# A change to a kernel

A Trainium2 kernel in raw Bass. Each change is traced through the code before it is run; then its result is given, and at the end why.

## The inputs

From the reference program:

~~~python
D_MODEL = 1024
BATCH = 1
SEQ = 256
DEPTH = 2
MIX_WIDTH = D_MODEL // 4
HEAD_DIM = 64
N_BRANCH = 4
A_WIDTH = MIX_WIDTH
A_GROUPS = A_WIDTH // HEAD_DIM
A_GROUP_DIM = A_WIDTH // A_GROUPS
A_CHUNK = 128
B_HEADS = MIX_WIDTH // HEAD_DIM
B_HEAD_DIM = HEAD_DIM
B_ROT_DIM = B_HEAD_DIM // 4
MOBA_BLOCK = 256
MOBA_TOPK = 3
MOBA_QBLK = 32
C_WIDTH = MIX_WIDTH
CONV_WIDTH = 3
D_HEADS = MIX_WIDTH // HEAD_DIM
D_NOPE = 64
D_ROPE = 32
D_V = 64
D_Q_LORA = 192
D_KV_LORA = 128
MLA_QBLK = 128
D_FF = 4 * D_MODEL
ROPE_THETA = 500000.0
NORM_EPS = 1e-6
SPLIT_SIZES = (A_WIDTH, A_WIDTH,
               B_HEADS * B_HEAD_DIM, B_HEADS * B_HEAD_DIM, B_HEADS * B_HEAD_DIM,
               C_WIDTH, C_WIDTH, C_WIDTH,
               D_Q_LORA, D_KV_LORA, D_ROPE,
               N_BRANCH * D_MODEL)
IN_COLS = (2 * A_WIDTH + 3 * B_HEADS * B_HEAD_DIM + 3 * C_WIDTH
           + D_Q_LORA + D_KV_LORA + D_ROPE + N_BRANCH * D_MODEL)
F32 = jnp.float32
def setup_inputs(seed: int = 0) -> dict:
    key = jax.random.key(seed)
    ks = jax.random.split(key, 20)
    L = DEPTH
    def nrm(k, shape, fan_in):
        return jax.random.normal(k, shape, F32) * (fan_in ** -0.5)
    def gain(k, shape):
        return 1.0 + 0.05 * jax.random.normal(k, shape, F32)
    return {
        'x': jax.random.normal(ks[0], (BATCH, SEQ, D_MODEL), F32),
        'g_pre_mix': gain(ks[1], (L, D_MODEL)),
        'w_in': nrm(ks[2], (L, D_MODEL, IN_COLS), D_MODEL),
        'a_ln_g': gain(ks[3], (L, A_WIDTH)),
        'a_ln_b': 0.02 * jax.random.normal(ks[4], (L, A_WIDTH), F32),
        'a_w_s': nrm(ks[5], (L, A_GROUPS, A_CHUNK, A_CHUNK), A_CHUNK),
        'a_b_s': gain(ks[6], (L, A_GROUPS, A_CHUNK)),
        'c_w_conv': nrm(ks[7], (L, CONV_WIDTH, C_WIDTH), CONV_WIDTH),
        'd_q_norm_g': gain(ks[8], (L, D_Q_LORA)),
        'd_w_uq': nrm(ks[9], (L, D_Q_LORA, D_HEADS, D_NOPE + D_ROPE), D_Q_LORA),
        'd_kv_norm_g': gain(ks[10], (L, D_KV_LORA)),
        'd_w_ukv': nrm(ks[11], (L, D_KV_LORA, D_HEADS, D_NOPE + D_V), D_KV_LORA),
        'w_branch': nrm(ks[12], (L, N_BRANCH, MIX_WIDTH, D_MODEL), MIX_WIDTH),
        'w_out': nrm(ks[13], (L, D_MODEL, D_MODEL), D_MODEL),
        'g_post_mix': gain(ks[14], (L, D_MODEL)),
        'g_pre_mlp': gain(ks[15], (L, D_MODEL)),
        'w_mlp_in': nrm(ks[16], (L, D_MODEL, D_FF), D_MODEL),
        'w_mlp_out': nrm(ks[17], (L, D_FF, D_MODEL), D_FF),
        'g_post_mlp': gain(ks[18], (L, D_MODEL)),
    }
def setup_inputs(seed=0):
    import zlib
    import numpy as np
    out = dict(_drawn_inputs(seed))
    spreads = {}
    factors = {'a_ln_g': 3.367, 'a_ln_b': 8.0, 'd_q_norm_g': 8.0, 'd_kv_norm_g': 4.335, 'a_b_s': 2.882}
    for name, (base, spread) in spreads.items():
        noise = np.random.default_rng([zlib.crc32(name.encode()), seed]).standard_normal(out[name].shape)
        drawn = base * np.exp(spread * noise) if base else spread * noise
        out[name] = __import__('jax').numpy.asarray(drawn.astype(out[name].dtype))
    for name, factor in factors.items():
        out[name] = (out[name] * factor).astype(out[name].dtype)
    return out
~~~

## The kernel

This version passes the check below. Parts that the changes do not touch are left out, as marked.

~~~python
from contextlib import ExitStack
import concourse.bass as bass
from concourse import mybir
F32 = mybir.dt.float32
F32R = mybir.dt.float32r
ALU = mybir.AluOpType
ACT = mybir.ActivationFunctionType
P = 128
NORM_EPS = 1e-6
LN_EPS = 1e-5
GELU_CUBE = 0.044715
GELU_SCALE = 0.7978845608028654
B_ROT = 16
D_NOPE, D_ROPE, D_V = 64, 32, 64
Q_LORA, KV_LORA = 192, 128
MASKED = -3.0e38
def hybrid_trunk(nc: bass.Bass, x_in: bass.AP, g_pre_mix: bass.AP, w_in: bass.AP, a_ln_g: bass.AP,
# ... lines 18 to 22 left out
    L, D, _ = w_in.shape
    S = x_in.shape[1]
    T = S // P
    KT = D // P
# ... lines 27 to 29 left out
    HEADS, HD = MIX // 64, 64
# ... lines 31 to 33 left out
    QK = D_NOPE + D_ROPE
# ... lines 35 to 40 left out
    C_D, C_FEAT, C_GATE, C_BRANCH, C_OUT, C_MLP = 4, 8, 12, 28, 32, 36
# ... lines 42 to 50 left out
    with ExitStack() as ctx:
        def sb(name, shape, dt=F32):
            return ctx.enter_context(nc.sbuf_tensor(name, shape, dt))[:]
        def sem(name):
            return ctx.enter_context(nc.semaphore(name))
        psum = ctx.enter_context(nc.psum_tensor("banks", [P, 8, 512], F32))[:]
# ... lines 57 to 61 left out
        xT_hi = xT_both[:, :, 0, :]
        xT_lo = xT_both[:, :, 1, :]
        brT_hi = sb("brT_hi", [P, NB * FT, S], F32R)
        brT_lo = sb("brT_lo", [P, NB * FT, S], F32R)
        gain_pre = sb("gain_pre", [P, D])
# ... lines 67 to 70 left out
        xn = rows.rearrange("p (t d) -> p t d", t=T)
# ... lines 72 to 102 left out
        kTD = sb("kTD", [P, HEADS, S])
# ... lines 104 to 110 left out
        tables = sb("tables", [P, T, 2 * (B_ROT // 2 + D_ROPE // 2)])
        ident = sb("ident", [P, P])
# ... lines 113 to 118 left out
        rstd = sb("rstd", [P, 4])
# ... lines 120 to 123 left out
        ln_mv = sb("ln_mv", [P, T, 2])
        ln_ms = sb("ln_ms", [P, T])
        ln_rstd = sb("ln_rstd", [P, T])
# ... lines 127 to 136 stand in the diff
        lo_ready = sem("lo_ready")
        chunk_used = sem("chunk_used")
        x_landed = [sem(f"x_landed{i}") for i in range(2 * T)]
        tables_landed = sem("tables_landed")
# ... lines 141 to 148 stand in the diff
        consts_ready = sem("consts_ready")
        x_updated = sem("x_updated")
        ss_ready = sem("ss_ready")
        ms_ready = sem("ms_ready")
        rstd_ready = sem("rstd_ready")
        xn_ready = sem("xn_ready")
        y_scaled = sem("y_scaled")
        xT_psum = sem("xT_psum")
        xT_hi_ready = sem("xT_hi_ready")
        xT_lo_ready = sem("xT_lo_ready")
        proj0_psum = sem("proj0_psum")
# ... lines 160 to 237 left out
        w_uq_padded = sem("w_uq_padded")
        SQUARES = [(0, "x", 0, 0)]
        for l in range(L):
# ... lines 241 to 246 stand in the diff
        UNITS += [(i, t, h) for t in range(T) for i in range(2, NB) for h in range(2)]
        FREES_CHUNK = [UNITS.index(u) for u in ((0, 1, 1), (1, 1, 1), (2, 1, 1), (3, 1, 1))]
        UNIT_PSUM = [n for n in range(len(UNITS)) if n not in FREES_CHUNK]
# ... lines 250 to 262 left out
        def shape_of(c):
            if c < C_D or C_GATE <= c < C_BRANCH:
                return 4, 512
            if c < C_FEAT:
                return 2, D_IN
            if c < C_BRANCH:
                return KT, 256
            if c < C_MLP:
                return 2, D
            return (KT, FFC) if c < C_IN2 or (c % 2 == 0 and c < CHUNKS - 3) else (2, D)
# ... lines 273 to 277 left out
        def part_of(c, h):
            return 2 * c + h - len([n for n in ONE_LOAD if n < c])
# ... lines 280 to 283 left out
        def raw_of(q):
            return early[q - EARLY[0]] if q in EARLY else raw[:, in_ring(q) % RAW, :]
        def landed(l, q, i=0):
            if q in EARLY:
                return early_landed[q - EARLY[0]], 16 * (l + 1)
            r = in_ring(q)
            return raw_landed[r % RAW], 16 * (l * ROUNDS + i * (8 // RAW) + r // RAW + 1)
# ... lines 291 to 293 left out
        def both(c):
            return view(w_hi, c), view(w_lo, c)
        def nth(l, per_layer, i):
            return l * per_layer + i + 1
        def used(l, c):
            return nth(l, CHUNKS, c) + RING
        def split_done(l, c, i=0):
# ... lines 301 to 306 stand in the diff
            return slice(h * (D // 2), (h + 1) * (D // 2))
        def apart(eng):
            eng.sem_inc(wait_passed, 1)
        block = ctx.enter_context(nc.Block())
        @block.sync
        def _(sp):
            def load(l, c, src, i=0):
                k, n = shape_of(c)
                m = k // halves(c)
                for h in range(halves(c)):
# ... lines 317 to 322 stand in the diff
                        apart(sp)
                    dst = raw_of(q)[:, 0:m * n].rearrange("p (k n) -> p k n", k=m)
# ... lines 325 to 330 stand in the diff
                for c in range(C_D):
# ... lines 332 to 338 stand in the diff
                    (vec_rows[0:6, :], c_w_conv[l].rearrange("k (f p) -> (k f) p", p=P)),
                    (vec_rows[6:7, :], d_q_norm_g[l, 0:P].unsqueeze(0)),
                    (vec_rows[7:8, 0:Q_LORA - P], d_q_norm_g[l, P:Q_LORA].unsqueeze(0)),
# ... lines 342 to 349 left out
                for g in range(A_GROUPS):
                    half = 64 * (g % 2)
                    side.append((bias_s[half:half + 64, g // 2, :], a_b_s[l, g].partition_broadcast(64)))
# ... lines 353 to 358 stand in the diff
                for c in range(C_FEAT, C_GATE):
                    col = COL_C + 256 * (c - C_FEAT) if c < C_GATE - 1 else 0
                    load(l, c, w_in_v[l, :, :, col:col + 256])
                sp.wait_ge(xn_ready, nth(l, 8, row_half(0, 1, 1)))
                sp.dma_start(gain_pre, g_pre_mlp[l].partition_broadcast(P)).then_inc(gain_pre_landed, 16)
                sp.dma_start(gain_post, g_post_mix[l].partition_broadcast(P)).then_inc(gain_post_landed, 16)
                for c in range(C_GATE, C_BRANCH):
                    g, kh = (c - C_GATE) // 2, (c - C_GATE) % 2
                    col = COL_GATE + 512 * g
                    load(l, c, w_in_v[l, :, 4 * kh:4 * kh + 4, col:col + 512])
# ... lines 369 to 376 left out
                with sp.Fori(0, PAIRS) as i:
# ... lines 378 to 384 left out
                sp.wait_ge(y_scaled, nth(l, 8, row_half(0, 1, 1)))
                sp.dma_start(gain_post, g_post_mlp[l].partition_broadcast(P)).then_inc(gain_post_landed, 16)
            for t in range(T):
                for h in range(2):
                    sp.wait_ge(x_updated, 8 + nth(L - 1, 8, row_half(1, t, h)))
                    sp.dma_start(out_v[t, :, columns(h)], x[:, t, columns(h)]).then_inc(stored, 16)
            sp.wait_ge(stored, 2 * 16 * T)
        @block.scalar
        def _(act):
            def split_half(l, c, h, i=0):
                q = part_of(c, h)
                act.wait_ge(*landed(l, q, i))
                if h == 0:
                    act.wait_ge(chunk_used, nth(l, CHUNKS, c + 4 * i))
                n = size_of(c) // halves(c)
                nc.scalar.copy(w_hi[:, c % RING, h * n:(h + 1) * n], raw_of(q)[:, 0:n]).then_inc(hi_ready, 1)
            def split(l, c, i=0):
                for h in range(halves(c)):
                    split_half(l, c, h, i)
            def x_squares(l, k, t):
                for h in range(2):
                    if k == 0:
                        act.wait_ge(x_landed[2 * t + h], 16)
                    act.wait_ge(x_updated, nth(l, 8, row_half(0, t, h)) + (4 if k == 0 else 8))
                    scratch = x_scratch if (l, k, t) == (0, 0, 0) else xn[:, t, :]
                    nc.scalar.activation(scratch[:, columns(h)], x[:, t, columns(h)], ACT.Square,
                                         scale=float(D) ** -0.5, accum_out=ss[:, t, h:h + 1]
                                         ).then_inc(ss_ready, 1)
            def y_square(l, k, t, h):
# ... lines 414 to 417 left out
                nc.scalar.activation(xn[:, t, columns(h)], psum[:, 2 * t + h, :], ACT.Square,
                                     scale=float(D) ** -0.5, accum_out=ss[:, T + t, h:h + 1]
                                     ).then_inc(ss_ready, 1)
            def xT_evacuate(l, k, t, blocks=range(2)):
                for b in blocks:
                    act.wait_ge(xT_psum, nth(l, 8, row_half(k, t, b)))
# ... lines 424 to 429 stand in the diff
                else:
                    act.wait_ge(chunk_used, used(l, C_GATE + 2 * g + 1))
                nc.scalar.activation(gate_v[:, g // 2, 2 * t + g % 2, :], psum[:, 6 + t, :], ACT.Tanh,
                                     scale=0.5).then_inc(gate_ready, 1)
            def merged_hi(l, t):
                for b in range(2):
                    act.wait_ge(mergedT_psum, nth(l, 4, 2 * t + b))
                    nc.scalar.activation(xT_hi[:, 4 * b:4 * b + 4, t * P:(t + 1) * P],
                                         psum[:, 2 + 2 * t + b, :].rearrange("p (k n) -> p k n", k=4),
                                         ACT.Copy, scale=0.5).then_inc(mergedT_hi_ready, 1)
            def head_exp(l, h):
                for t in range(T):
                    act.wait_ge(scores_masked, nth(l, 16, 2 * h + t))
                    part = probs[:, h % 2, 0:P] if t == 0 else probs[:, h % 2, P:3 * P]
                    nc.scalar.activation(part, part, ACT.Exp, bias=neg_max[:, h % 2, t:t + 1], scale=-1.0,
                                         accum_out=row_sum[:, h // 4, t, h % 4:h % 4 + 1]).then_inc(probs_ready, 1)
            def head_copy(l, h):
                act.wait_ge(probsT_psum, nth(l, 8, h))
                nc.scalar.copy(probsT[:, h % 2, :], psum[:, 2, 0:3 * P]).then_inc(probsT_copied, 1)
            def branch_hi(l, i, src):
                nc.scalar.copy(brT_hi[:, FT * i:FT * i + FT, :].rearrange("p f n -> p (f n)"), src
                               ).then_inc(brT_hi_ready, 1)
            def side_step(l, s):
                if C_GATE < s <= C_BRANCH and (s - C_GATE) % 2 == 0:
                    gate_tanh(l, (s - C_GATE) // 2 - 1, 0)
                if s == 4:
                    act.wait_ge(vec_psum, nth(l, 1, 0))
                    nc.scalar.copy(vec_cols, psum[:, 6, 0:9]).then_inc(vec_copied, 1)
                    act.wait_ge(wsT_psum, nth(l, 1, 0))
                    nc.scalar.copy(w_sT.rearrange("p g t -> p (g t)"), psum[:, 7, :]).then_inc(wsT_copied, 1)
                    act.wait_ge(proj_copied, nth(l, 4, 3))
                    nc.scalar.activation(av_tmp, proj[:, :, 0:MIX], ACT.Square).then_inc(av_squared, 1)
                if s == 6:
                    act.wait_ge(av_inner, nth(l, 1, 0))
                    nc.scalar.activation(av_tmp, av_tmp, ACT.Tanh, scale=GELU_SCALE).then_inc(av_tanh, 1)
                    for n, dst in enumerate((qTB, kTB)):
                        act.wait_ge(qkTB_psum, nth(l, 2, n))
                        nc.scalar.copy(dst.rearrange("p f n -> p (f n)"), psum[:, 6 + n, :]).then_inc(qkTB_copied, 1)
                if s == 8:
                    act.wait_ge(chunk_used, used(l, C_FEAT - 1))
                    for t in range(T):
                        nc.scalar.copy(d_in[:, t, :], psum[:, 4 + t, 0:D_IN]).then_inc(d_in_copied, 1)
                    act.wait_ge(d_in_copied, nth(l, 2, 1))
                    for t in range(T):
                        for n, (a, b) in enumerate(((0, Q_LORA), (Q_LORA, Q_LORA + KV_LORA))):
                            nc.scalar.activation(psum[:, 4 + t, a:b], psum[:, 4 + t, a:b], ACT.Square,
                                                 scale=float(b - a) ** -0.5, accum_out=ssD[:, n, t:t + 1]).then_inc(ssD_ready, 1)
                if s == 10:
# ... lines 478 to 481 left out
                    nc.scalar.activation(cqT[0:Q_LORA - P, 1, :], psum[0:Q_LORA - P, 5, 0:S], ACT.Copy,
                                         scale=vec_cols[0:Q_LORA - P, 7:8]).then_inc(d_latentT_copied, 1)
# ... lines 484 to 497 left out
                if s == 13:
                    act.wait_ge(u_inner, nth(l, 1, 0))
                    nc.scalar.activation(u_tmp, u_tmp, ACT.Tanh, scale=GELU_SCALE).then_inc(u_tanh, 1)
                if s in (13, 14):
                    for n in range(2):
                        j = 2 * (s - 13) + n
                        act.wait_ge(qkTD_psum, nth(l, 4, j))
                        dst = (qTD, kTD)[j // 2][0:QK, 2 * (j % 2):2 * (j % 2) + 2, :]
                        nc.scalar.copy(dst, psum[0:QK, 4 + n, :].rearrange("p (h n) -> p h n", h=2)
# ... lines 507 to 523 left out
            def proj_copy(l, g, t):
                if t == 0:
                    act.wait_ge(proj0_psum, nth(l, 2, g))
# ... lines 527 to 553 stand in the diff
                    if (g, t) == (0, T - 1):
                        split(l, 4)
                        split(l, 5)
                for s in range(4, C_BRANCH + 1):
                    if s in (5, 6):
                        split(l, s + 3)
# ... lines 560 to 565 left out
                    elif s == 10:
                        split(l, s + 3)
                    else:
                        side_step(l, s)
                        split(l, s + 3)
                split(l, C_OUT)
                split(l, C_OUT + 1)
# ... lines 573 to 575 left out
                split(l, C_OUT + 3)
# ... lines 577 to 580 left out
                x_squares(l, 1, 0)
# ... lines 582 to 589 left out
                def hidden_copy(t):
# ... lines 591 to 594 left out
                    nc.scalar.copy(hidden_rows[:, t, 0:2 * FFC], psum[:, 2 * t, :]).then_inc(hidden_copied, 1)
# ... lines 596 to 628 left out
                split(l, CHUNKS - 2)
                hidden_copy_part(STEPS - 2)
                hidden_round(STEPS - 2)
                split(l, CHUNKS - 1)
                hidden_copy_part(STEPS - 1)
                hidden_round(STEPS - 1)
                if l + 1 < L:
                    split(l + 1, 0)
                for h in range(2):
                    y_square(l, 1, 0, h)
                if l + 1 < L:
                    x_squares(l + 1, 0, 0)
                    split(l + 1, 1)
                y_square(l, 1, 1, 0)
                if l + 1 < L:
                    xT_evacuate(l + 1, 0, 0)
                y_square(l, 1, 1, 1)
        @block.vector
        def _(dve):
            v = nc.vector
            def split_half(l, c, h, i=0):
                q = part_of(c, h)
                dve.wait_ge(hi_ready, nth(l, HALVES, q + 8 * i))
                n = size_of(c) // halves(c)
                cut = slice(h * n, (h + 1) * n)
                v.tensor_tensor(w_lo[:, c % RING, cut], raw_of(q)[:, 0:n],
                                w_hi[:, c % RING, cut].bitcast(F32), ALU.subtract).then_inc(lo_ready, 1)
            def split(l, c, i=0):
# ... lines 657 to 669 stand in the diff
                    cut = slice(t * P, (t + 1) * P)
                    v.tensor_tensor(xT_lo[:, 4 * b:4 * b + 4, cut],
                                    psum[:, 4 + 2 * t + b, :].rearrange("p (k n) -> p k n", k=4),
# ... lines 673 to 690 stand in the diff
                v.tensor_tensor(xn[:, t, columns(h)], psum[:, 2 * t + h, :], gain_post[:, columns(h)], ALU.mult
                                ).then_inc(y_scaled, 1)
            def residual(l, k, t):
                dve.wait_ge(rstd_ready, SQUARES.index((l, "y", k, t)) + 1)
                for h in range(2):
                    dve.wait_ge(y_scaled, nth(l, 8, row_half(k, t, h)))
                    v.scalar_tensor_tensor(x[:, t, columns(h)], xn[:, t, columns(h)], rstd[:, T + t:T + t + 1],
                                           x[:, t, columns(h)], ALU.mult, ALU.add).then_inc(x_updated, 1)
            def rope(l, x1, x2, cos, sin, shape, products, n, per_layer):
# ... lines 700 to 706 left out
                v.tensor_tensor(tmp[0], x1, cos, ALU.mult)
                v.tensor_tensor(tmp[1], x2, sin, ALU.mult)
                v.tensor_tensor(tmp[2], x2, cos, ALU.mult)
                v.tensor_tensor(tmp[3], x1, sin, ALU.mult).then_inc(products, 1)
                dve.wait_ge(products, nth(l, per_layer, n))
                return tmp
            def table(offset, half, shape):
                t = tables[:, :, offset:offset + half]
                return t.unsqueeze(2).broadcast_to(shape) if len(shape) == 4 else t
            def head_mask(l, h):
                scale = -(float(HD) ** -0.5 if h < 4 else float(QK) ** -0.5)
# ... lines 718 to 739 left out
            def side_step(l, s):
# ... lines 741 to 753 left out
                if s == 5:
                    dve.wait_ge(av_squared, nth(l, 1, 0))
                    v.tensor_scalar(av2, av_tmp, GELU_CUBE, 1.0, ALU.mult, ALU.add).then_inc(av_poly, 1)
                    dve.wait_ge(av_poly, nth(l, 1, 0))
                    v.tensor_tensor(av_tmp, av2, proj[:, :, 0:MIX], ALU.mult).then_inc(av_inner, 1)
# ... lines 759 to 769 left out
                if s == 7:
                    dve.wait_ge(ln_rstd_ready, nth(l, 1, 0))
                    for t in range(T):
                        v.tensor_scalar(av2[:, t, :], av2[:, t, :], ln_mv[:, t, 0:1], ln_rstd[:, t:t + 1],
                                        ALU.subtract, ALU.mult).then_inc(ln_centred, 1)
# ... lines 775 to 777 left out
                    v.tensor_tensor(av2, av2, ln_g.unsqueeze(1).broadcast_to(wide), ALU.mult).then_inc(ln_scaled, 1)
                    dve.wait_ge(ln_scaled, nth(l, 1, 0))
                    v.tensor_tensor(av2, av2, ln_b.unsqueeze(1).broadcast_to(wide), ALU.add).then_inc(ln_ready, 1)
# ... lines 781 to 788 left out
                if s == 11:
                    dve.wait_ge(chunk_used, used(l, C_FEAT + 2))
# ... lines 791 to 794 left out
                    v.tensor_tensor(z[:, :, 2:S + 2], conv, banks[2], ALU.mult).then_inc(z_ready, 1)
# ... lines 796 to 809 left out
                    v.tensor_tensor(conv, conv, banks[0], ALU.mult).then_inc(c_out_ready, 1)
                if s == 12:
# ... lines 812 to 827 left out
                    v.tensor_scalar(u2, u_tmp, GELU_CUBE, 1.0, ALU.mult, ALU.add).then_inc(u_poly, 1)
                    dve.wait_ge(u_poly, nth(l, 1, 0))
                    v.tensor_tensor(u_tmp, u2, psum[:, 3, :], ALU.mult).then_inc(u_inner, 1)
                if s == 13:
                    dve.wait_ge(u_tanh, nth(l, 1, 0))
                    v.scalar_tensor_tensor(u2, u_tmp, 1.0, psum[:, 3, :], ALU.add, ALU.mult).then_inc(u_gelu, 1)
# ... lines 834 to 838 left out
                if s == 15:
# ... lines 840 to 843 left out
                    v.tensor_tensor(a_out.rearrange("p (f t n) -> p f t n", f=FT, t=T), sv,
                                    bias_s.unsqueeze(2).broadcast_to(four), ALU.add).then_inc(sv_biased, 1)
                    dve.wait_ge(sv_biased, nth(l, 1, 0))
                    v.scalar_tensor_tensor(a_out, u2, 0.5, a_out, ALU.mult, ALU.mult).then_inc(a_out_ready, 1)
# ... lines 848 to 852 left out
            def gate_unit(l, n):
# ... lines 854 to 856 left out
                else:
                    dve.wait_ge(unit_psum, nth(l, 12, UNIT_PSUM.index(n)))
# ... lines 859 to 861 left out
                v.scalar_tensor_tensor(merged[:, 2 * t + h, :] if i == 0 else gate, gate, 1.0,
                                       psum[:, 4 + n % 4, :], ALU.add, ALU.mult).then_inc(unit_gated, 1)
            def add_last(l, t, h):
                dve.wait_ge(unit_gated, nth(l, 16, UNITS.index((3, t, h))))
# ... lines 866 to 869 left out
            def merged_lo(l, t):
                for b in range(2):
                    dve.wait_ge(mergedT_hi_ready, nth(l, 4, 2 * t + b))
                    cut = slice(t * P, (t + 1) * P)
                    v.scalar_tensor_tensor(xT_lo[:, 4 * b:4 * b + 4, cut],
                                           psum[:, 2 + 2 * t + b, :].rearrange("p (k n) -> p k n", k=4), 0.5,
                                           xT_hi[:, 4 * b:4 * b + 4, cut].bitcast(F32),
                                           ALU.mult, ALU.subtract).then_inc(mergedT_lo_ready, 1)
# ... lines 878 to 896 stand in the diff
                    normalise(l, 0, 1)
                    split_half(l, 3, 1)
                    xT_evacuate(l, 0, 1)
                for c in range(4, 7):
                    split(l, c)
                dve.wait_ge(tables_landed, 16)
                for s in range(4, C_BRANCH + 1):
                    if s in (5, 6):
                        split(l, s + 3)
# ... lines 906 to 909 left out
                    else:
                        side_step(l, s)
                        split(l, s + 3)
# ... lines 913 to 955 left out
                def hidden_square(k, i=0):
# ... lines 957 to 965 left out
                    v.scalar_tensor_tensor(hidden_sq, hidden_relu[:, k % 2, :], 0.0, hidden_relu[:, k % 2, :],
                                           ALU.max, ALU.mult).then_inc(hidden_squared, 1)
# ... lines 968 to 979 left out
                with dve.Fori(0, PAIRS) as i:
                    for b in range(2):
                        c = C_LOOP + 2 * b
                        split(l, c + 2, i)
# ... lines 984 to 987 left out
                split(l, CHUNKS - 2)
                hidden_square(STEPS - 2)
                hidden_low(STEPS - 2)
                split(l, CHUNKS - 1)
                hidden_square(STEPS - 1)
                hidden_low(STEPS - 1)
                if l + 1 < L:
                    split(l + 1, 0)
# ... lines 996 to 998 left out
                if l + 1 < L:
                    normalise(l + 1, 0, 0)
                    split_half(l + 1, 1, 0)
                scale_y(l, 1, 1, 0)
                if l + 1 < L:
                    xT_evacuate(l + 1, 0, 0)
# ... lines 1005 to 1007 left out
                    split_half(l + 1, 2, 0)
                residual(l, 1, 1)
# ... lines 1010 to 1016 stand in the diff
                            pattern=[[-1, P]], channel_multiplier=1).then_inc(consts_ready, 1)
            g.memset(causal, 0.0).then_inc(consts_ready, 1)
# ... lines 1019 to 1025 left out
            def inverse_rms(n):
                _, which, _, t = SQUARES[n]
# ... lines 1028 to 1030 left out
                pool.wait_ge(ms_ready, 2 * n + 1)
                pool.wait_ge(ss_ready, 2 * n + 2)
                g.tensor_tensor(ms[:, row, 1:2], ms[:, row, 0:1], ss[:, row, 1:2], ALU.add).then_inc(ms_ready, 1)
# ... lines 1034 to 1040 stand in the diff
                pool.wait_ge(side_landed, 16 * nth(l, 14, 13))
                apart(pool)
                g.affine_select(out=w_s, in_=w_s, compare_op=ALU.is_ge, fill=0.0, base=0,
# ... lines 1044 to 1054 left out
                for i in range(1, NB - 1):
                    for j in range(4):
                        pool.wait_ge(unit_gated, nth(l, 16, UNITS.index((i, j // 2, j % 2))))
# ... lines 1058 to 1064 left out
        def _(pe):
            def product(dst, lhs, rhs, first, last):
                (l_hi, l_lo), (r_hi, r_lo) = lhs, rhs
                nc.tensor.matmul(dst, l_hi, r_hi, start=first, stop=False)
                nc.tensor.matmul(dst, l_hi, r_lo, start=False, stop=False)
# ... lines 1070 to 1083 stand in the diff
                    for j in range(4):
                        last = nc.tensor.transpose(psum[:, 2 + 2 * t + b, j * P:(j + 1) * P],
                                                   merged[:, 2 * t + b, j * P:(j + 1) * P], ident)
                    last.then_inc(mergedT_psum, 1)
            def xT(kt, cut=slice(0, S)):
                return xT_hi[:, kt, cut], xT_lo[:, kt, cut]
            def tokens(t):
                return slice(t * P, (t + 1) * P)
            def feature_major(l, c, bank, f=None):
                hi, lo = both(c)
                for f in range(2) if f is None else (f,):
                    cut = slice(f * P, (f + 1) * P)
                    for kt in range(KT):
                        last = product(psum[:, bank, f * S:(f + 1) * S], (hi[:, kt, cut], lo[:, kt, cut]), xT(kt),
                                       kt == 0, kt == KT - 1)
                return last
            def feature_major_wide(l, c, bank, f):
                hi, lo = both(c)
                cut = slice(f * P, (f + 1) * P)
                for kt in range(KT):
                    wide = (psum[:, bank, :], hi[:, kt, cut], xT_both[:, kt, :, :].rearrange("p b n -> p (b n)"))
                    narrow = (psum[:, bank, 0:S], lo[:, kt, cut], xT_hi[:, kt, :])
                    if kt < KT - 1:
# ... lines 1107 to 1120 left out
            def feature_major_begun(l, c, bank, f):
                hi, lo = both(c)
# ... lines 1123 to 1125 left out
            def feature_major_rest(l, c, bank, f):
                hi, lo = both(c)
# ... lines 1128 to 1131 left out
            def keep_warm(n):
                for _ in range(n):
                    nc.tensor.transpose(psum[:, 3, 0:P], ident, ident)
# ... lines 1135 to 1185 left out
            def side_after(l, c):
                if c == 3:
                    pe.wait_ge(side_landed, 16 * nth(l, 14, 13))
                    apart(pe)
                    nc.tensor.transpose(psum[:, 6, 0:9], vec_rows, ident[0:9, 0:9]).then_inc(vec_psum, 1)
# ... lines 1191 to 1214 left out
                if c == 10:
# ... lines 1216 to 1219 left out
                    for t in range(T):
                        dst = psum[:, 4 + t, 0:HEADS * QK]
# ... lines 1222 to 1224 left out
                    for t in range(T):
                        nc.tensor.matmul(psum[:, 6 + t, :], ckvT[:, tokens(t)], w_ukv, start=True, stop=True
                                         ).then_inc(kvD_psum, 1)
                if c in (12, 13):
# ... lines 1229 to 1234 left out
                    for b in range(2):
                        for j in range(2):
                            for t in range(T):
                                last = nc.tensor.transpose(psum[0:QK, 4 + b, j * S + t * P:j * S + (t + 1) * P],
                                                           src[:, t, 2 * b + j, :], ident)
# ... lines 1240 to 1250 left out
                if c in (16, 18, 20, 22):
                    pair_values(l, (c - 16) // 2)
                if 14 <= c < 22:
# ... lines 1254 to 1302 stand in the diff
                                           kt == 0, kt == KT - 1)
                        if t == 1:
                            last.then_inc(chunk_used, 1)
                        elif kh == 1:
                            last.then_inc(proj0_psum, 1)
                side_after(l, 3)
                for c in range(C_D, C_FEAT):
                    wait_chunk(l, c)
                    hi, lo = both(c)
                    for t in range(T):
                        for j in range(2):
                            kt = 2 * (c - C_D) + j
                            last = product(psum[:, 4 + t, 0:D_IN], xT(kt, tokens(t)), (hi[:, j, :], lo[:, j, :]),
                                           kt == 0, kt == KT - 1)
# ... lines 1317 to 1319 left out
                for c in range(C_FEAT, C_GATE):
                    wait_chunk(l, c)
                    feature_major(l, c, c - C_FEAT).then_inc(chunk_used, 1)
                    side_after(l, c)
                pe.wait_ge(qkvD_copied, nth(l, 1, 0))
                for c in range(C_GATE, C_BRANCH):
                    g, kh = (c - C_GATE) // 2, (c - C_GATE) % 2
                    wait_chunk(l, c)
                    hi, lo = both(c)
# ... lines 1329 to 1339 left out
                for n, (i, t, h) in enumerate(UNITS):
# ... lines 1341 to 1349 left out
                    hi, lo = both(c)
# ... lines 1351 to 1357 left out
                def output(l, c, t, h):
                    hi, lo = both(c)
# ... lines 1360 to 1384 left out
                for t in range(T):
                    if t == 1:
                        pe.wait_ge(lo_ready, split_done(l, C_IN2) - 1)
# ... lines 1388 to 1391 left out
                    for k in range(2):
                        wait_chunk(l, C_MLP + k)
                        hi, lo = both(C_MLP + k)
                        for kt in range(KT):
                            if k == 0 and kt % 4 == 0:
                                pe.wait_ge(xT_lo_ready, nth(l, 8, row_half(1, t, kt // 4)))
# ... lines 1398 to 1408 left out
                def mlp_out(k, c, i=0, first=False, last=False, tiles=range(T), cols=range(2)):
# ... lines 1410 to 1413 left out
                    hi, lo = both(c)
# ... lines 1415 to 1474 left out
~~~

## The check

Each version is built for the chip and then run in the instruction-level simulator with its race detector on. The run must end, and the outputs must be finite and agree with the reference within bounds. A version can fail by a data race, a semaphore race, a deadlock, NaN or inf, wrong values, a read of memory that it has not written, or a refusal by the build. The simulator fills memory that was never written with NaN and refuses most reads of bytes that still belong to an earlier tile.

## Change 1, to the kernel above

~~~diff
--- before.py
+++ after.py
@@ -127,10 +127,11 @@
         neg_max = sb("neg_max", [P, 2, T])
         row_sum = sb("row_sum", [P, 2, T, HEADS])
         inv_sum = sb("inv_sum", [P, 2, T, HEADS])
-        start_mark = sb("start_mark", [P, 3])
+        start_mark = sb("start_mark", [P, 4])
         gain_rows = av_tmp[0:KT, 0, 0:P]
         gain_cols = sb("gain_cols", [P, KT])
         x_scratch = proj[:, 0, :]
+        xT_first = kTD.rearrange("p h s -> p (h s)")
         early_landed = [sem(f"early_landed{s}") for s in range(len(EARLY))]
         raw_landed = [sem(f"raw_landed{s}") for s in range(RAW)]
         hi_ready = sem("hi_ready")
@@ -141,8 +142,9 @@
         gain_rows_landed = sem("gain_rows_landed")
         gain_cols_psum = sem("gain_cols_psum")
         gain_cols_ready = sem("gain_cols_ready")
-        x_gained = sem("x_gained")
-        gain_psum = sem("gain_psum")
+        first_xT_psum = sem("first_xT_psum")
+        first_xT_act = sem("first_xT_act")
+        first_xT_dve = sem("first_xT_dve")
         gain_pre_landed = sem("gain_pre_landed")
         gain_post_landed = sem("gain_post_landed")
         side_landed = sem("side_landed")
@@ -241,6 +243,7 @@
             SQUARES += [(l, "x", 0, 1), (l, "y", 0, 0), (l, "x", 1, 0), (l, "y", 0, 1), (l, "x", 1, 1), (l, "y", 1, 0)]
             SQUARES += [(l + 1, "x", 0, 0), (l, "y", 1, 1)] if l + 1 < L else [(l, "y", 1, 1)]
         TAIL = 3
+        FIRST_ORDER = [(g, t) for g in range(2) for t in range(T)]
         PROJ_ORDER = [(g, t) for t in range(T) for g in range(2)]
         ORDER_C, ORDER_A, ORDER_B, ORDER_D = range(4)
         UNITS = [(i, t, h) for i in range(2) for t in range(T) for h in range(2)]
@@ -301,6 +304,10 @@
             return nth(l, HALVES, part_of(c, halves(c) - 1) + 8 * i) + 2 * RING
         def row_half(k, t, h):
             return 4 * k + 2 * t + h
+        def xT_half(l, k, t, h):
+            return row_half(k, 1 - t if (l, k) == (0, 0) else t, h)
+        def proj_order(l):
+            return FIRST_ORDER if l == 0 else PROJ_ORDER
         def hidden_slot(k):
             return 4 if k == STEPS - 1 else 2 * (k % 2)
         def columns(h):
@@ -317,6 +324,8 @@
                     q = part_of(c, h)
                     if q not in EARLY:
                         sp.wait_ge(lo_ready, nth(l, HALVES, out_of_ring(in_ring(q) - RAW) + 8 * i) + 2 * RING)
+                        if l == 0 and C_D <= c < C_FEAT:
+                            sp.wait_ge(proj0_psum, 1)
                     elif l > 0:
                         sp.wait_ge(merged_ready, nth(l - 1, 4, 3))
                     if c == C_GATE - 1:
@@ -325,6 +334,7 @@
                     sp.dma_start(dst, src[:, h * m:(h + 1) * m, :]).then_inc(landed(l, q)[0], 16)
             for h in range(2):
                 sp.dma_start(x[:, 0, columns(h)], x_v[0, :, columns(h)]).then_inc(x_landed[h], 16)
+            sp.dma_start(gain_rows, g_pre_mix[0].rearrange("(k p) -> k p", p=P)).then_inc(gain_rows_landed, 16)
             for l in range(L):
                 if l > 0:
                     sp.dma_start(gain_pre, g_pre_mix[l].partition_broadcast(P)).then_inc(gain_pre_landed, 16)
@@ -332,7 +342,7 @@
                     g, kh = c // 2, c % 2
                     col = COL_AV + 512 * g
                     load(l, c, w_in_v[l, :, 4 * kh:4 * kh + 4, col:col + 512])
-                    if l == 0 and c == 2:
+                    if l == 0 and c == 0:
                         for h in range(2):
                             sp.dma_start(x[:, 1, columns(h)], x_v[1, :, columns(h)]).then_inc(x_landed[2 + h], 16)
                 side = [
@@ -353,6 +363,8 @@
                 sp.wait_ge(consts_ready, CONSTS)
                 for dst, src in side:
                     sp.dma_start(dst, src).then_inc(side_landed, 16)
+                if l == 0:
+                    sp.dma_start(tables, rope_tables.rearrange("(t p) n -> p t n", p=P)).then_inc(tables_landed, 16)
                 for c in range(C_D, C_FEAT):
                     k0 = 2 * (c - C_D)
                     load(l, c, w_in_v[l, :, k0:k0 + 2, COL_D:COL_D + D_IN])
@@ -424,6 +436,26 @@
                     nc.scalar.copy(xT_hi[:, 4 * b:4 * b + 4, t * P:(t + 1) * P],
                                    psum[:, 4 + 2 * t + b, :].rearrange("p (k n) -> p k n", k=4)
                                    ).then_inc(xT_hi_ready, 1)
+            def first_xT_scale():
+                act.wait_ge(gain_cols_ready, 1)
+                for kt in (0, 1, 4, 5):
+                    act.wait_ge(first_xT_psum, kt // 2 + 1)
+                    nc.scalar.activation(xT_first[:, kt * P:(kt + 1) * P],
+                                         psum[:, 4 + kt // 2, (kt % 2) * P:(kt % 2 + 1) * P], ACT.Copy,
+                                         scale=gain_cols[:, kt:kt + 1]).then_inc(first_xT_act, 1)
+            def first_xT_round(b):
+                act.wait_ge(first_xT_dve, 2 * b + 2)
+                act.wait_ge(first_xT_act, 2 * b + 2)
+                nc.scalar.copy(xT_hi[:, 4 * b:4 * b + 4, 0:P],
+                               xT_first[:, b * 4 * P:(b + 1) * 4 * P].rearrange("p (k n) -> p k n", k=4)
+                               ).then_inc(xT_hi_ready, 1)
+            def second_xT_scale(b):
+                act.wait_ge(xT_psum, nth(0, 8, row_half(0, 1, b)))
+                for j in range(4):
+                    kt = 4 * b + j
+                    last = nc.scalar.activation(xT_hi[:, kt, P:2 * P], psum[:, 6 + b, j * P:(j + 1) * P], ACT.Copy,
+                                                scale=gain_cols[:, kt:kt + 1])
+                last.then_inc(xT_hi_ready, 1)
             def gate_tanh(l, g, t):
                 if t == 0:
                     act.wait_ge(gate_psum, nth(l, 8, g))
@@ -527,27 +559,29 @@
                 else:
                     act.wait_ge(chunk_used, used(l, 2 * g + 1))
                 nc.scalar.copy(proj[:, t, 512 * g:512 * g + 512], psum[:, 2 * t + g, :]).then_inc(proj_copied, 1)
-            nc.scalar.dma_start(gain_rows, g_pre_mix[0].rearrange("(k p) -> k p", p=P)).then_inc(gain_rows_landed, 16)
             x_squares(0, 0, 0)
             for l in range(L):
                 if l == 0:
+                    first_xT_scale()
                     split_half(l, 0, 0)
-                    xT_evacuate(l, 0, 0, (0,))
+                    x_squares(l, 0, 1)
                     split_half(l, 0, 1)
-                    xT_evacuate(l, 0, 0, (1,))
-                    split(l, 1)
+                    second_xT_scale(0)
+                    split_half(l, 1, 0)
+                    second_xT_scale(1)
+                    split_half(l, 1, 1)
+                    first_xT_round(0)
                     split_half(l, 2, 0)
-                    x_squares(l, 0, 1)
+                    first_xT_round(1)
                     split_half(l, 2, 1)
                     split(l, 3)
-                    xT_evacuate(l, 0, 1)
                 else:
                     split(l, 2)
                     split_half(l, 3, 0)
                     x_squares(l, 0, 1)
                     split_half(l, 3, 1)
                     xT_evacuate(l, 0, 1)
-                for n, (g, t) in enumerate(PROJ_ORDER):
+                for g, t in proj_order(l):
                     proj_copy(l, g, t)
                     if (g, t) == (1, T - 1):
                         split(l, 6)
@@ -657,13 +691,11 @@
                 for h in range(halves(c)):
                     split_half(l, c, h, i)
             def normalise(l, k, t):
-                if (l, k) != (0, 0):
-                    dve.wait_ge(gain_pre_landed, 16 * (2 * l + k))
+                dve.wait_ge(gain_pre_landed, 16 * (2 * l + k))
                 dve.wait_ge(rstd_ready, SQUARES.index((l, "x", k, t)) + 1)
                 for h in range(2):
-                    gain = psum[:, 6 + h, :] if (l, k) == (0, 0) else gain_pre[:, columns(h)]
                     v.scalar_tensor_tensor(xn[:, t, columns(h)], x[:, t, columns(h)], rstd[:, t:t + 1],
-                                           gain, ALU.mult, ALU.mult).then_inc(xn_ready, 1)
+                                           gain_pre[:, columns(h)], ALU.mult, ALU.mult).then_inc(xn_ready, 1)
             def xT_evacuate(l, k, t, blocks=range(2)):
                 for b in blocks:
                     dve.wait_ge(xT_hi_ready, nth(l, 8, row_half(k, t, b)))
@@ -673,18 +705,31 @@
                                     xT_hi[:, 4 * b:4 * b + 4, cut].bitcast(F32), ALU.subtract
                                     ).then_inc(xT_lo_ready, 1)
             def normalise_first():
-                dve.wait_ge(gain_cols_psum, 1)
-                v.tensor_copy(gain_cols, psum[:, 2, 0:KT]).then_inc(gain_cols_ready, 1)
+                scale_rows(0)
+            def scale_rows(t):
+                dve.wait_ge(rstd_ready, SQUARES.index((0, "x", 0, t)) + 1)
                 for h in range(2):
-                    dve.wait_ge(gain_psum, h + 1)
-                    dve.wait_ge(x_landed[h], 16)
-                    v.tensor_tensor(xn[:, 0, columns(h)], x[:, 0, columns(h)], psum[:, 6 + h, :], ALU.mult
-                                    ).then_inc(x_gained, 1)
-                dve.wait_ge(rstd_ready, SQUARES.index((0, "x", 0, 0)) + 1)
-                for h in range(2):
-                    dve.wait_ge(x_gained, h + 1)
-                    v.tensor_scalar(xn[:, 0, columns(h)], xn[:, 0, columns(h)], rstd[:, 0:1], None, ALU.mult
+                    v.tensor_scalar(xn[:, t, columns(h)], x[:, t, columns(h)], rstd[:, t:t + 1], None, ALU.mult
                                     ).then_inc(xn_ready, 1)
+            def first_xT_scale():
+                for kt in (2, 3, 6, 7):
+                    dve.wait_ge(first_xT_psum, kt // 2 + 1)
+                    v.tensor_scalar(xT_first[:, kt * P:(kt + 1) * P],
+                                    psum[:, 4 + kt // 2, (kt % 2) * P:(kt % 2 + 1) * P], gain_cols[:, kt:kt + 1],
+                                    None, ALU.mult).then_inc(first_xT_dve, 1)
+            def first_xT_low(b):
+                dve.wait_ge(xT_hi_ready, nth(0, 8, xT_half(0, 0, 0, b)))
+                v.tensor_tensor(xT_lo[:, 4 * b:4 * b + 4, 0:P],
+                                xT_first[:, b * 4 * P:(b + 1) * 4 * P].rearrange("p (k n) -> p k n", k=4),
+                                xT_hi[:, 4 * b:4 * b + 4, 0:P].bitcast(F32), ALU.subtract).then_inc(xT_lo_ready, 1)
+            def second_xT_low(b):
+                dve.wait_ge(xT_hi_ready, nth(0, 8, xT_half(0, 0, 1, b)))
+                for j in range(4):
+                    kt = 4 * b + j
+                    last = v.scalar_tensor_tensor(xT_lo[:, kt, P:2 * P], psum[:, 6 + b, j * P:(j + 1) * P],
+                                                  gain_cols[:, kt:kt + 1], xT_hi[:, kt, P:2 * P].bitcast(F32),
+                                                  ALU.mult, ALU.subtract)
+                last.then_inc(xT_lo_ready, 1)
             def scale_y(l, k, t, h):
                 dve.wait_ge(gain_post_landed, 16 * nth(l, 2, k))
                 dve.wait_ge(ss_ready, 2 * SQUARES.index((l, "y", k, t)) + h + 1)
@@ -878,19 +923,26 @@
             v.memset(start_mark[:, 0:1], 0.0).then_inc(lo_ready, 2 * RING)
             v.memset(start_mark[:, 1:2], 0.0).then_inc(chunk_used, RING)
             v.memset(start_mark[:, 2:3], 0.0).then_inc(x_updated, 8)
+            v.memset(start_mark[:, 3:4], 0.0).then_inc(xT_psum, 2)
             for l in range(L):
                 if l == 0:
                     normalise_first()
+                    dve.wait_ge(gain_cols_psum, 1)
+                    v.tensor_copy(gain_cols, psum[:, 2, 0:KT]).then_inc(gain_cols_ready, 1)
+                    dve.wait_ge(gain_cols_ready, 1)
+                    first_xT_scale()
                     split_half(l, 0, 0)
-                    xT_evacuate(l, 0, 0, (0,))
+                    scale_rows(1)
                     split_half(l, 0, 1)
-                    xT_evacuate(l, 0, 0, (1,))
-                    split(l, 1)
-                    split(l, 2)
-                    split_half(l, 3, 0)
-                    normalise(l, 0, 1)
-                    split_half(l, 3, 1)
-                    xT_evacuate(l, 0, 1)
+                    second_xT_low(0)
+                    split_half(l, 1, 0)
+                    second_xT_low(1)
+                    split_half(l, 1, 1)
+                    first_xT_low(0)
+                    split_half(l, 2, 0)
+                    first_xT_low(1)
+                    split_half(l, 2, 1)
+                    split(l, 3)
                 else:
                     split_half(l, 2, 1)
                     split_half(l, 3, 0)
@@ -1010,7 +1062,6 @@
         @block.gpsimd
         def _(pool):
             g = nc.gpsimd
-            sp_tables = rope_tables.rearrange("(t p) n -> p t n", p=P)
             g.memset(ident, 0.0).then_inc(consts_ready, 1)
             pool.wait_ge(consts_ready, 1)
             g.affine_select(out=ident, in_=ident, compare_op=ALU.not_equal, fill=1.0, base=0,
@@ -1034,7 +1085,6 @@
                 pool.wait_ge(ms_ready, 2 * n + 2)
                 g.tensor_tensor(rstd[:, row:row + 1], ms[:, row, 1:2], minus_half[:, 0:1], ALU.pow
                                 ).then_inc(rstd_ready, 1)
-            pool.dma_start(tables, sp_tables).then_inc(tables_landed, 16)
             for l in range(L):
                 for n in range(0 if l == 0 else 8 * l + 1, 8 * l + 2):
                     inverse_rms(n)
@@ -1070,14 +1120,16 @@
                 return nc.tensor.matmul(dst, l_lo, r_hi, start=False, stop=last)
             def wait_chunk(l, c, i=0):
                 pe.wait_ge(lo_ready, split_done(l, c, i))
+            def transpose_x_block(l, k, t, b):
+                pe.wait_ge(xn_ready, nth(l, 8, row_half(k, t, b)))
+                for j in range(4):
+                    kt = 4 * b + j
+                    last = nc.tensor.transpose(psum[:, 4 + 2 * t + b, j * P:(j + 1) * P],
+                                               xn[:, t, kt * P:(kt + 1) * P], ident)
+                last.then_inc(xT_psum, 1)
             def transpose_x(l, k, t):
                 for b in range(2):
-                    pe.wait_ge(xn_ready, nth(l, 8, row_half(k, t, b)))
-                    for j in range(4):
-                        kt = 4 * b + j
-                        last = nc.tensor.transpose(psum[:, 4 + 2 * t + b, j * P:(j + 1) * P],
-                                                   xn[:, t, kt * P:(kt + 1) * P], ident)
-                    last.then_inc(xT_psum, 1)
+                    transpose_x_block(l, k, t, b)
             def transpose_merged(l, t):
                 for b in range(2):
                     pe.wait_ge(merged_ready, nth(l, 4, 2 * t + b))
@@ -1254,49 +1306,50 @@
                     head_transpose(l, c - 14)
                 if c in (13, 15, 17, 19):
                     pair_scores(l, (c - 13) // 2)
-            def spread_gains():
+            def gain_columns():
                 pe.wait_ge(gain_rows_landed, 16)
                 nc.tensor.transpose(psum[:, 2, 0:KT], gain_rows, ident[0:KT, 0:KT]).then_inc(gain_cols_psum, 1)
-                keep_warm(2)
-                pe.wait_ge(gain_cols_ready, 1)
-                for h in range(2):
-                    for j in range(4):
-                        kt = 4 * h + j
-                        last = nc.tensor.transpose(psum[:, 6 + h, j * P:(j + 1) * P],
-                                                   gain_cols[:, kt:kt + 1].broadcast_to([P, P]), ident)
-                    last.then_inc(gain_psum, 1)
+            def first_transposes():
+                for kt in range(KT):
+                    if kt % 4 == 0:
+                        pe.wait_ge(xn_ready, kt // 4 + 1)
+                    last = nc.tensor.transpose(psum[:, 4 + kt // 2, (kt % 2) * P:(kt % 2 + 1) * P],
+                                               xn[:, 0, kt * P:(kt + 1) * P], ident)
+                    if kt % 2 == 1:
+                        last.then_inc(first_xT_psum, 1)
+            def first_products():
+                for kt in range(KT):
+                    c, j = kt // 4, kt % 4
+                    pe.wait_ge((first_xT_act, first_xT_dve)[kt // 2 % 2], 2 * (kt // 4) + kt % 2 + 1)
+                    if kt in (6, 7):
+                        transpose_x_block(0, 0, 1, kt - 6)
+                    if j % 2 == 0:
+                        pe.wait_ge(*landed(0, part_of(c, j // 2)))
+                    last = nc.tensor.matmul(psum[:, 0, :], xT_first[:, kt * P:(kt + 1) * P],
+                                            raw_of(part_of(c, j // 2))[:, (j % 2) * 512:(j % 2 + 1) * 512],
+                                            start=kt == 0, stop=kt == KT - 1)
+                last.then_inc(proj0_psum, 1)
             pe.wait_ge(consts_ready, 2)
             for l in range(L):
                 if l == 0:
+                    keep_warm(11)
+                    gain_columns()
                     keep_warm(5)
-                    spread_gains()
-                    keep_warm(6)
                     pe.wait_ge(consts_ready, CONSTS)
-                    transpose_x(l, 0, 0)
-                def first_products():
-                    hi, lo = both(0)
-                    dst = psum[:, 0, :]
-                    pe.wait_ge(xT_hi_ready, 1)
-                    pe.wait_ge(hi_ready, 1)
-                    for kt in range(2):
-                        nc.tensor.matmul(dst, xT_hi[:, kt, tokens(0)], hi[:, kt, :], start=kt == 0, stop=False)
-                    pe.wait_ge(lo_ready, split_done(0, 0) - 1)
-                    for kt in range(2):
-                        nc.tensor.matmul(dst, xT_hi[:, kt, tokens(0)], lo[:, kt, :], start=False, stop=False)
-                    pe.wait_ge(xT_lo_ready, 1)
-                    for kt in range(2):
-                        nc.tensor.matmul(dst, xT_lo[:, kt, tokens(0)], hi[:, kt, :], start=False, stop=False)
-                for g, t in PROJ_ORDER:
+                    first_transposes()
+                    keep_warm(2)
+                    first_products()
+                for g, t in proj_order(l):
                     for kh in range(2):
                         c = 2 * g + kh
-                        if (l, c, t) == (0, 0, 0):
-                            first_products()
-                        pe.wait_ge(xT_lo_ready, nth(l, 8, row_half(0, t, kh)))
+                        if (l, g, t) == (0, 0, 0):
+                            continue
+                        pe.wait_ge(xT_lo_ready, nth(l, 8, xT_half(l, 0, t, kh)))
                         hi, lo = both(c)
-                        for j in range(2 if (l, c, t) == (0, 0, 0) else 0, 4):
-                            if (c, t, j) == (3, 0, 2 if l == 0 else 2):
+                        for j in range(4):
+                            if l > 0 and (c, t, j) == (3, 0, 2):
                                 transpose_x(l, 0, 1)
-                            if t == 0 and j % 2 == 0:
+                            if j % 2 == 0 and (t == 0 or (l, g) == (0, 0)):
                                 pe.wait_ge(lo_ready, split_done(l, c) - 1 + j // 2)
                             kt = 4 * kh + j
                             last = product(psum[:, 2 * t + g, :], xT(kt, tokens(t)), (hi[:, j, :], lo[:, j, :]),
~~~

### Trace

1. The hunks in order.
 - `start_mark` grows to `[P, 4]`; `xT_first` becomes a view of `kTD`.
 - `x_gained` and `gain_psum` go; `first_xT_psum`, `first_xT_act` and `first_xT_dve` come.
 - `FIRST_ORDER`, `xT_half` and `proj_order` are added.
 - SP: `proj0_psum` wait for layer 0 chunks 4..7; `gain_rows` load moved here; `x[:, 1]` loads after chunk 0; `tables` load moved from Pool.
 - ACT: `first_xT_scale` (banks 4, 6), `first_xT_round`, `second_xT_scale` (banks 6, 7), new start order, `proj_order`.
 - DVE: `normalise` always waits; `scale_rows`, `first_xT_scale` (banks 5, 7), `first_xT_low`, `second_xT_low`; a fourth start memset adds 2 to `xT_psum`.
 - PE: `transpose_x_block`, `gain_columns`, `first_transposes` (banks 4..7), `first_products` (bank 0, plain fp32), and changed waits in the projection loop.

2. Size and legality. `kTD` is `[P, 4, 256]`, 1024 fp32 per partition, and `xT_first` uses 8 blocks of 128, an exact fit. `start_mark` grows by 4 bytes. `first_products` multiplies F32 `xT_first` by `raw_of(...)`, which the splits read without a bitcast beside `.bitcast(F32)` operands, so both sides are F32. The output is 512 fp32, one bank. Each raw half holds 2*512 = 1024 columns, and `(j % 2) * 512` stays inside. `ACT.Copy` with a `[P, 1]` scale has the form used for `cqT`. Legal.

3. Gains. PE waits `gain_rows_landed` 16 and transposes to bank 2. DVE waits `gain_cols_psum`, copies, then waits `gain_cols_ready` before using `gain_cols` as a pointer scalar. The Trainium skill's VectorE page warns that such a same-engine read is stale without a wait; `dve.wait_ge(gain_cols_ready, 1)` supplies it. ACT waits the same value. Meanwhile PE writes bank 3 (`keep_warm`) or banks 4..7, never bank 2.

4. Row scaling. `scale_rows(0)` waits `rstd_ready` 1. Is x landed for DVE? ACT waited `x_landed` before Square, Pool waits both `ss_ready` counts, and `rstd` follows, so the chain orders the load. For t=1, ACT writes scratch in `xn[:, 1]`, and DVE overwrites it after `rstd_ready` 2, which is behind those squares. The `x_updated` needs are 5, 6 and then 7, 8 against a start of 8. `xn_ready` goes 1, 2, 3, 4.

5. First transposes. kt=0..3 wait `xn_ready` 1, and kt=4..7 wait 2. `first_xT_psum` reaches 1..4 for banks 4..7. ACT takes kt 0, 1 at count 1 and kt 4, 5 at count 3. DVE takes kt 2, 3 at 2 and kt 6, 7 at 4. Each bank is finished by PE before its single reader enters, so no bank is shared.

6. First products. kt=0, 1 wait ACT 1, 2; kt=2, 3 wait DVE 1, 2; kt=4, 5 wait ACT 3, 4; kt=6, 7 wait DVE 3, 4. These match the increments. Does the transpose at kt=6 overwrite bank 6 too soon? ACT's reads of it are kt 4, 5, already awaited at count 4. At kt=7 the wait for DVE 4 precedes `transpose_x_block(0, 0, 1, 1)`, so bank 7 is free as well. The open group in bank 0 is not disturbed, because the PSUM page limits a first matmul's clear to its own bank.

7. Could `xT_psum` be met by different increments? DVE adds 2 at the start and PE adds 1 and 1. ACT waits 3 and 4. PE's first increment stands behind `xn_ready` 3, raised by DVE instructions after that memset, so the sequence is fixed as 2, 3, 4. The k=1 transposes then give 5 onward, matching `nth(0, 8, 4)`.

8. The swapped order. ACT raises `xT_hi_ready` by second(0), second(1), round(0), round(1): 1, 2, 3, 4. `xT_half(0,0,1,b)` is b, so DVE waits 1, 2; for t=0 it waits 3, 4. `xT_lo_ready` follows the same order. PE waits 1, 2 for (0,1) and 3, 4 for (1,0). `first_xT_round(b)` waits 2b+2 on both scale semaphores, covering all four blocks. In `second_xT_scale(0)` only the fourth write increments; the PSUM page calls the ScalarE queue strict FIFO and says an engine-attached increment fires on completion. DVE enters bank 6 only afterwards, while ACT moves to bank 7.

9. Projection loop. (0,0) is skipped, and `first_products` supplies `proj0_psum` 1. (1,0) supplies 2, and `proj_copy` waits 1 and 2. `chunk_used` rises at (0,1) for chunks 0, 1 and at (1,1) for 2, 3, in chunk order. With g=0 and t=1 the first reader of the split weights, the condition `(l, g) == (0, 0)` keeps the `lo_ready` waits. In layer 1 the condition reduces to the old one. The bank 2 product comes after DVE's gain copy, because PE has awaited `first_xT_dve`. Bank 6, reused by `vec_psum`, is released by `xT_lo_ready` 1.

10. Raw buffers. PE now reads raw parts 0..3, while ring reuse formerly depended only on `lo_ready`. Could SP overwrite a part first? Parts from chunk 4 on wait `proj0_psum` 1, and SP's order carries that to every later load. Chunks 2 and 3 carry no such wait; whether they reuse a slot of parts 0..3 depends on `RAW` and `EARLY`, whose values are left out. The printed lines show no such reuse. Layer 1 loads of early parts wait `merged_ready`, after all of this.

11. Lifetime of `xT_first`. Its printed later writer is ACT's `kTD` copy behind `qkTD_psum`. PE reaches that after awaiting `xT_lo_ready` 4, hence after its own reads and DVE's `first_xT_low`. Hidden Pool constant lines and the layout of `early` cannot be checked here.

12. Cycles. ACT squares x0, Pool gives rstd, DVE scales, PE transposes, both scale. ACT then runs half 0, squares x1 and half 1, and waits `xT_psum` 3. PE needs DVE's `scale_rows(1)`, which needs only half 0 and rstd 2. SP's `proj0_psum` wait stands after chunks 0..3 and the side loads, and of SP's loads `first_products` needs only parts 0..3, `x` and `gain_rows`, all issued before that wait. ACT's split of chunk 4 follows `proj_copy` (0,1), whose inputs are all earlier. No cycle.

13. `normalise` is no longer called for (0,0). Its waits are 16 for (0,1) and 32 for (1,0), matching one load in layer 0 and the next at layer 1's head. `tables_landed` still reaches 16, now from SP; the DVE wait remains.

14. Weighing. No printed line gives a fault. The riskiest new access is PE's direct read of the raw parts, closed by `sp.wait_ge(proj0_psum, 1)` before chunk 4, with residual doubt about chunks 2 and 3 and the hidden buffers. Next is the reuse of banks 6 and 7, closed by the ACT and DVE scale counts. The forecast is a pass.

Verdict before the run: it passes the check (chance of passing: 84 in 100).

### Result

The version passed the check.

## Why change 1 passed

A near version failed with a data race:

~~~text
PsumBankConflict: PSUM bank conflict (core 0): Activation READ(banks) and the earlier PE WRITE(banks) both use PSUM bank 4, partitions 0-31, and nothing orders them: the earlier instruction is PE instruction #21 and engine Activation is only synchronized with PE instructions through #18.
Prior Instruction I-2967 :  PE Matmult out=[dt.float32@banks_set+2432:[[4096, 128], [1, 128]]] in=[dt.float32@ident_set:[[128, 128], [1, 128]], dt.float32@rows_set+384:[[2048, 128], [1, 128]]] start_tensor_calc=True stop_tensor_calc=True is_transpose=True tile_size=(128, 128) tile_position=(0, 0)  update:S[first_xT_psum]++1
[cut]
~~~

From that version to this one (the hunks that bear on the fault; 2 others are left out):

~~~diff
--- before.py
+++ after.py
@@ -439,12 +439,12 @@
             def first_xT_scale():
                 act.wait_ge(gain_cols_ready, 1)
-                for kt in range(0, KT, 2):
-                    act.wait_ge(first_xT_psum, kt + 1)
+                for kt in (0, 1, 4, 5):
+                    act.wait_ge(first_xT_psum, kt // 2 + 1)
                     nc.scalar.activation(xT_first[:, kt * P:(kt + 1) * P],
-                                         psum[:, 4 + kt // 4, (kt % 4) * P:(kt % 4 + 1) * P], ACT.Copy,
-                                         scale=gain_cols[:, kt:kt + 1]).then_inc(first_xT_even, 1)
+                                         psum[:, 4 + kt // 2, (kt % 2) * P:(kt % 2 + 1) * P], ACT.Copy,
+                                         scale=gain_cols[:, kt:kt + 1]).then_inc(first_xT_act, 1)
             def first_xT_round(b):
-                act.wait_ge(first_xT_odd, 2 * b + 2)
-                act.wait_ge(first_xT_even, 2 * b + 2)
+                act.wait_ge(first_xT_dve, 2 * b + 2)
+                act.wait_ge(first_xT_act, 2 * b + 2)
                 nc.scalar.copy(xT_hi[:, 4 * b:4 * b + 4, 0:P],
                                xT_first[:, b * 4 * P:(b + 1) * 4 * P].rearrange("p (k n) -> p k n", k=4)
@@ -713,9 +713,9 @@
                                     ).then_inc(xn_ready, 1)
             def first_xT_scale():
-                for kt in range(1, KT, 2):
-                    dve.wait_ge(first_xT_psum, kt + 1)
+                for kt in (2, 3, 6, 7):
+                    dve.wait_ge(first_xT_psum, kt // 2 + 1)
                     v.tensor_scalar(xT_first[:, kt * P:(kt + 1) * P],
-                                    psum[:, 4 + kt // 4, (kt % 4) * P:(kt % 4 + 1) * P], gain_cols[:, kt:kt + 1],
-                                    None, ALU.mult).then_inc(first_xT_odd, 1)
+                                    psum[:, 4 + kt // 2, (kt % 2) * P:(kt % 2 + 1) * P], gain_cols[:, kt:kt + 1],
+                                    None, ALU.mult).then_inc(first_xT_dve, 1)
             def first_xT_low(b):
                 dve.wait_ge(xT_hi_ready, nth(0, 8, xT_half(0, 0, 0, b)))
@@ -1314,14 +1314,16 @@
                     if kt % 4 == 0:
                         pe.wait_ge(xn_ready, kt // 4 + 1)
-                    nc.tensor.transpose(psum[:, 4 + kt // 4, (kt % 4) * P:(kt % 4 + 1) * P],
-                                        xn[:, 0, kt * P:(kt + 1) * P], ident).then_inc(first_xT_psum, 1)
+                    last = nc.tensor.transpose(psum[:, 4 + kt // 2, (kt % 2) * P:(kt % 2 + 1) * P],
+                                               xn[:, 0, kt * P:(kt + 1) * P], ident)
+                    if kt % 2 == 1:
+                        last.then_inc(first_xT_psum, 1)
             def first_products():
                 for kt in range(KT):
                     c, j = kt // 4, kt % 4
+                    pe.wait_ge((first_xT_act, first_xT_dve)[kt // 2 % 2], 2 * (kt // 4) + kt % 2 + 1)
                     if kt in (6, 7):
                         transpose_x_block(0, 0, 1, kt - 6)
                     if j % 2 == 0:
                         pe.wait_ge(*landed(0, part_of(c, j // 2)))
-                    pe.wait_ge((first_xT_even, first_xT_odd)[kt % 2], kt // 2 + 1)
                     last = nc.tensor.matmul(psum[:, 0, :], xT_first[:, kt * P:(kt + 1) * P],
                                             raw_of(part_of(c, j // 2))[:, (j % 2) * 512:(j % 2 + 1) * 512],
~~~

The easiest place to break is the start, where PE fills banks 4 to 7 with eight transposes while ACT and DVE scale them.

The rule is in the PSUM page of the Trainium skill and in the message. Two engines may not touch one bank and quadrant unordered, even at disjoint columns.

The version holds because `psum[:, 4 + kt // 2, ...]` puts two blocks in each bank, and `if kt % 2 == 1` increments only after the second. ACT takes kt 0, 1, 4, 5 (banks 4 and 6) and DVE takes 2, 3, 6, 7 (banks 5 and 7), each after `kt // 2 + 1`. PE has then finished the bank, and only one engine reads it. PE reuses banks 6 and 7 only after counts of 4 on `first_xT_act` and `first_xT_dve`.

The near version packed four blocks per bank with `4 + kt // 4` and released each one by `kt + 1`. The message's write at `banks_set+2432` is 2048 + 384, so bank 4, kt 3, read from `rows_set+384`. That is PE #21, so #18 is kt 0. The ACT read is likely the one of kt 0, released after #18 while kt 3 was unordered. ACT and DVE also shared each bank with no order between them; that pair is not named by the message.

On a chip. No chip run of this version is shown, and a pass in the simulator leaves that open.

The trace in hindsight. The forecast was right. Step 5 decided it: counts 1 to 4 release banks 4 to 7, each complete and with a single reader, which is exactly what the near version lacked. Step 6 closed the reuse: ACT 4 is awaited at kt 5, DVE 4 at kt 7, before each block is rewritten. Step 10 rested on left-out values of `RAW` and `EARLY` for chunks 2 and 3, and step 11 on the unprinted layout of `early`; the clean run settles both for the simulator. Step 14 ranked the raw-part read as riskiest, while the near run's fault was in the PSUM banks.

To carry over. When transposes in one PSUM bank and quadrant are handed block by block to ScalarE or VectorE, check that each reader's wait covers the last PE write to all of it, or that PE waits for that reader before it writes there again, and that two reading engines never share it unordered.
